# A change to a kernel

A Trainium2 kernel in Tile. Each change is traced through the code before it is run; then its result is given, and at the end why.

## The inputs

From the reference program:

~~~python
D_MODEL = 1024
BATCH = 1
SEQ = 1024
DEPTH = 1
CHUNK = 128
GM_GROUPS = 8
GM_WIDTH = 512
GM_GROUP_DIM = GM_WIDTH // GM_GROUPS
N_HEADS = 8
N_KV_HEADS = 2
HEAD_DIM = 64
Q_PER_KV = N_HEADS // N_KV_HEADS
Q_WIDTH = N_HEADS * HEAD_DIM
KV_WIDTH = N_KV_HEADS * HEAD_DIM
WINDOW = 128
BLOCK = 128
N_BRANCH = 2
D_FF = ((-(-8 * D_MODEL // 3) + 255) // 256) * 256
IN_WIDTH = 2 * GM_WIDTH + Q_WIDTH + 2 * KV_WIDTH + N_BRANCH * D_MODEL
N_MOD = 6
EPS = 1e-6
NEG_INF = -1e30
kernel_name = "hybrid_gmlp_swa_alibi_adaln_encoder"
_drawn_inputs = setup_inputs
def setup_inputs(seed: int = 0) -> dict:
    key = jax.random.key(seed)
    ks = jax.random.split(key, 20)
    f32 = jnp.float32
    def nrm(k, shape, scale):
        return jax.random.normal(k, shape, f32) * scale
    def gain(k, shape):
        return 1.0 + 0.02 * jax.random.normal(k, shape, f32)
    L, D = DEPTH, D_MODEL
    return {
        "x": nrm(ks[0], (BATCH, SEQ, D), 1.0),
        "c": nrm(ks[1], (BATCH, D), 1.0),
        "w_ada": nrm(ks[2], (L, D, N_MOD * D), 0.5 * D ** -0.5),
        "b_ada": nrm(ks[3], (L, N_MOD * D), 0.02),
        "norm1_g": gain(ks[4], (L, D)),
        "w_in": nrm(ks[5], (L, D, IN_WIDTH), D ** -0.5),
        "gm_v_g": gain(ks[6], (L, GM_WIDTH)),
        "gm_w_s": nrm(ks[7], (L, GM_GROUPS, CHUNK, CHUNK), CHUNK ** -0.5),
        "gm_b_s": gain(ks[8], (L, GM_GROUPS, CHUNK)),
        "q_norm_g": gain(ks[9], (L, HEAD_DIM)),
        "k_norm_g": gain(ks[10], (L, HEAD_DIM)),
        "attn_sink": nrm(ks[11], (L, N_HEADS), 0.5),
        "w_a": nrm(ks[12], (L, GM_WIDTH, D), GM_WIDTH ** -0.5),
        "w_b": nrm(ks[13], (L, Q_WIDTH, D), Q_WIDTH ** -0.5),
        "w_o": nrm(ks[14], (L, D, D), D ** -0.5),
        "norm2_g": gain(ks[15], (L, D)),
        "w_ffn_in": nrm(ks[16], (L, D, 2 * D_FF), D ** -0.5),
        "w_ffn_out": nrm(ks[17], (L, D_FF, D), D_FF ** -0.5),
    }
def setup_inputs(seed=0):
    import zlib
    import numpy as np
    out = dict(_drawn_inputs(seed))
    spreads = {}
    factors = {'b_ada': 2.792,
     'norm1_g': 8.0,
     'gm_v_g': 8.0,
     'gm_b_s': 8.0,
     'q_norm_g': 8.0,
     'k_norm_g': 8.0,
     'attn_sink': 8.0,
     'norm2_g': 8.0}
    for name, (base, spread) in spreads.items():
        noise = np.random.default_rng([zlib.crc32(name.encode()), seed]).standard_normal(out[name].shape)
        drawn = base * np.exp(spread * noise) if base else spread * noise
        out[name] = __import__('jax').numpy.asarray(drawn.astype(out[name].dtype))
    for name, factor in factors.items():
        out[name] = (out[name] * factor).astype(out[name].dtype)
    return out
~~~

## The kernel

This version passes the check below. Parts that the changes do not touch are left out, as marked.

~~~python
from contextlib import ExitStack
import concourse.bass as bass
import concourse.tile as tile
from concourse import mybir
from concourse.masks import make_identity
from concourse._compat import with_exitstack
F32 = mybir.dt.float32
F32R = mybir.dt.float32r
BF16 = mybir.dt.bfloat16
AF = mybir.ActivationFunctionType
ALU = mybir.AluOpType
AX = mybir.AxisListType
PSUM = bass.MemoryType.PSUM
P = 128
D = 1024
S = 1024
KT = D // P
HALF = 512
NT = HALF // P
NB = S // P
GW = 512
GROUPS = 8
HD = 64
NH = 8
NKV = 2
QPK = NH // NKV
DFF = 2816
NF = DFF // P
EPS = 1e-6
NEG = -1e30
UNIT = 1024
FA, FB, FC = 2, 1, 4
# ... lines 33 to 39 stand in the diff
    WAIT = {"V": 0.08, "A": 0.08, "T": 0.4, "G": 0.1, "load": 3.5, "pair": 4.8, "row": 4.6, "none": 0.0, "store": 4.0}
    def __init__(self):
        self.ops, self.last, self.users = [], {}, {}
    def add(self, eng, cost, fn, reads=(), writes=()):
        n = len(self.ops)
        deps = set()
        for r in reads:
            if r in self.last:
                deps.add(self.last[r])
        for w in writes:
            deps.update(self.users.get(w, ()))
            if w in self.last:
                deps.add(self.last[w])
        for r in reads:
            self.users.setdefault(r, []).append(n)
        for w in writes:
            self.last[w], self.users[w] = n, []
        self.ops.append((eng, self.COST[cost], fn, deps, self.WAIT.get(cost, self.WAIT.get(eng))))
    def order(self, free):
        n = len(self.ops)
        late = [1e9] * n
        t = 0.0
        for i, (eng, cost, *_) in enumerate(self.ops):
            if eng == "T":
# ... lines 64 to 71 left out
        while len(start) < n:
            best = None
            for e, q in queues.items():
                for i in q[:1] if e in "TD" else q:
                    deps = self.ops[i][3]
                    if all(j in done for j in deps):
                        at = max([now[e]] + [done[j] for j in deps])
                        key = (max(at, now[e] + 0.3), late[i], i)
                        if best is None or key < best[0]:
                            best = (key, e, i, at)
            _, e, i, at = best
            queues[e].remove(i)
            start[i] = at
            now[e] = at + self.ops[i][1]
            done[i] = now[e] + self.ops[i][4]
        return sorted(range(n), key=lambda i: (start[i], i))
    def run(self, free):
        for i in self.order(free):
            if self.ops[i][2] is not None:
                self.ops[i][2]()
@with_exitstack
def kernel_body(
    ctx: ExitStack,
# ... lines 95 to 100 stand in the diff
    w_ada2: bass.AP,
    w_u: bass.AP,
    w_v: bass.AP,
    w_q: bass.AP,
    w_kv: bass.AP,
    w_ga: bass.AP,
    w_gb: bass.AP,
    w_s: bass.AP,
    w_ab: bass.AP,
    w_o: bass.AP,
    w_gate: bass.AP,
    w_up: bass.AP,
    w_out: bass.AP,
    outT: bass.AP,
):
    nc = tc.nc
    in_order = [False]
    class Engine:
        def __init__(self, eng):
            self.eng = eng
        def __getattr__(self, name):
            f = getattr(self.eng, name)
            def call(*args, **kw):
# ... lines 124 to 128 left out
    V, A, G, T = (Engine(e) for e in (nc.vector, nc.scalar, nc.gpsimd, nc.tensor))
# ... lines 130 to 136 left out
    dram = ctx.enter_context(tc.tile_pool(name="dram", bufs=1, space=bass.MemoryType.DRAM))
    psum = ctx.enter_context(pool("psum", 4, space=PSUM))
# ... lines 139 to 143 left out
        return psum.tile([P, 512], F32, tag="mm", name=nm("mm"))
    def at_bank():
        return psum.tile([P, 512], F32, tag="at", name=nm("at"))
# ... lines 147 to 163 left out
    def load(dst, src):
        ins = nc.sync.dma_start(dst, src)
        if not manual[0]:
            tc.keep_in_program_order(ins)
# ... lines 168 to 178 left out
    def raw_unit(src, halves=False):
        r = wpool.tile([P, UNIT], F32, tag="raw", name=nm("raw"))
        if halves:
            load(r.rearrange("p (h c) -> p h c", h=2),
                 src.rearrange("(h a) (b c) -> (a b) h c", h=2, b=2))
        else:
            load(r, src)
# ... lines 186 to 191 left out
        (eng or V).tensor_tensor(l, r, h.bitcast(F32), op=ALU.subtract)
        return h, l
    def mm3(out, a, b, first, last):
        T.matmul(out, a[0], b[0], start=first, stop=False)
        T.matmul(out, a[0], b[1], start=False, stop=False)
        T.matmul(out, a[1], b[0], start=False, stop=last)
    ident = const.tile([P, P], F32, tag="ident", name="ident")
    make_identity(nc, ident)
    ones = const.tile([P, P], F32, tag="ones", name="ones")
    V.memset(ones, 1.0)
    zeros = const.tile([P, P], F32R, tag="zeros", name="zeros")
    V.tensor_scalar(zeros, ones, 0.0, None, op0=ALU.mult)
# ... lines 204 to 207 left out
    epsc = const.tile([P, 1], F32, tag="epsc", name="epsc")
    V.memset(epsc, EPS)
# ... lines 210 to 213 left out
    def load_cond():
        load(cc[:, :80], cols)
    def silu_rows():
        pcs = [at_bank() for _ in range(2)]
        for i in range(KT):
            T.transpose(pcs[i // 4][:, (i % 4) * P : (i % 4 + 1) * P],
# ... lines 220 to 232 left out
    def ada_dot(r, col, cast=None, then=None, dot=None):
        c1 = slice(col, col + 1)
        if dot is None:
            dot = acc_mod[:, c1]
            V.scalar_tensor_tensor(out=r, in0=r, scalar=1.0, in1=silu_c, op0=ALU.mult, op1=ALU.mult,
                                   accum_out=dot)
# ... lines 239 to 248 left out
        A.activation(mod[:, c1], dot, AF.Identity, bias=added[:, c1], scale=factor)
    def ada_pair(k):
        r = midt(F32, 2)
        if k > 3:
            load(r.rearrange("p a b -> p (a b)"), w_ada1[k])
        else:
            for i in range(2):
                load(r[:, i, :], blocks(w_ada1[k])[i])
        return r
    x1d = dram.tile([D, S], F32, tag="x1d", name="x1d")
    hd = dram.tile([2, D, HALF], F32, tag="hd", name="hd")
    cd = dram.tile([P, D], F32, tag="cd", name="cd")
    pd = dram.tile([2, KT, 2, P, HALF], F32, tag="pd", name="pd")
    md = dram.tile([2, PLAIN_GATES * P, HALF], F32, tag="md", name="md")
    NP = NF // 2
    wS = dram.tile([NP, P, 4 * HALF], F32, tag="wS", name="wS")
    tA = dram.tile([NP, P, 4 * HALF], F32, tag="tA", name="tA")
    tB = dram.tile([NP, P, 4 * HALF], F32, tag="tB", name="tB")
    sO = dram.tile([KT // 2, P, 4 * HALF], F32, tag="sO", name="sO")
    sF = dram.tile([READY, P, 4 * HALF], F32, tag="sF", name="sF")
    apool_ctx = ExitStack()
    apool = apool_ctx.enter_context(pool("apool"))
    attp = apool_ctx.enter_context(pool("attp", 6))
    silu_c = apool.tile([P, D], F32, tag="silu_c", name="silu_c")
    rows = apool.tile([P, GW + 2 * HD + NH], F32, tag="rows", name="rows")
    vgain, gq, gk = rows[:, :GW], rows[:, GW : GW + HD], rows[:, GW + HD : GW + 2 * HD]
    sinkb = rows[:, GW + 2 * HD :]
    gqk = apool.tile([P, HD], F32, tag="gqk", name="gqk")
    nsink = apool.tile([P, NH], F32, tag="nsink", name="nsink")
    bias = apool.tile([P, NH, 384], BF16, tag="bias", name="bias")
    def attention_constants():
        load(rows, rowv.partition_broadcast(P))
        tc.keep_in_program_order(V.scalar_tensor_tensor(
            out=gqk, in0=gq, scalar=HD ** -0.5, in1=gk, op0=ALU.mult, op1=ALU.mult))
        V.tensor_scalar(nsink, sinkb, -1.0, None, op0=ALU.mult)
    def bias_base():
        d0, d1 = tmp()[:, :384], tmp()[:, :384]
        G.iota(d0, pattern=[[1, 384]], base=-P, channel_multiplier=-1,
# ... lines 287 to 300 stand in the diff
    def keep_going(bank, one, zero, n):
        for _ in range(n):
            T.matmul(bank, zero, one.unsqueeze(1).to_broadcast([P, 4, P]), start=False, stop=False)
    def rstd(sums, n, r):
        ms = sm(5, "ms")
        V.tensor_scalar(ms[:, :n], sums, 1.0 / D, EPS, op0=ALU.mult, op1=ALU.add)
        G.tensor_tensor(r[:, :n], ms[:, :n], nhalf[:, :n], op=ALU.pow)
    def col_rstd(ss, n, r):
        pt = at_bank()
        for i in range(n):
            T.matmul(pt[:, i : i + 1], ss[:, i * P : (i + 1) * P], ones[:, 0:1], start=True, stop=True)
        rstd(pt[:, :n], n, r)
    def spread(r, n):
        bc = at_bank()
        for i in range(n):
            T.transpose(bc[:, i * P : (i + 1) * P], r[:, i : i + 1].to_broadcast([P, P]), ident)
        return bc[:, : n * P]
    def ss_tile():
        return small.tile([P, 640], F32, tag="ss", name=nm("ss"), bufs=1)
    rcol = [const.tile([P, 5], F32, tag=f"rcol{i}", name=f"rcol{i}") for i in range(4)]
    def sumsq(src, first, ss):
        if first:
            A.activation(ss, src, AF.Square)
        else:
            q = tmp()
            A.activation(q, src, AF.Square)
            V.tensor_tensor(ss, ss, q, op=ALU.add)
    def modulate(src, rb, k, sc, sh, hH, hL, dst):
        shift = mod[:, sh + k : sh + k + 1]
        V.scalar_tensor_tensor(out=dst, in0=src, scalar=mod[:, sc + k : sc + k + 1], in1=rb,
                               op0=ALU.mult, op1=ALU.mult)
        A.activation(hH, dst, AF.Identity, bias=shift)
        V.scalar_tensor_tensor(out=hL, in0=dst, scalar=shift, in1=hH.bitcast(F32),
                               op0=ALU.add, op1=ALU.subtract)
    def split(src, dh, dl, eng=None):
        A.copy(dh, src)
        (eng or V).tensor_tensor(dl, src, dh.bitcast(F32), op=ALU.subtract)
    def kv_norms(banks, n):
        ms = sm(10, "kms")
        i = 0
        for bk, w in banks:
            m = w // 256
            kk = tmp()[:, : 2 * P].rearrange("p (t c) -> p t c", c=P)
            A.activation(kk[:, :m, :], bk[:, :w].rearrange("p (t c) -> p t c", c=256)[:, :, :P],
                         AF.Square)
# ... lines 346 to 366 left out
    def k_transpose(i, kds):
        n = len(kds)
        pt = at_bank()
        for h in range(NKV):
            for a, kd in enumerate(kds):
                o = (h * n + a) * P
                T.transpose(pt[:, o : o + P], kd[:, h].rearrange("p a b -> p (a b)"), ident)
# ... lines 374 to 377 left out
    def q_norm(q):
        qq = tmp()
        A.activation(qq, q, AF.Square)
        ms = sm(NH, "qms")
        V.tensor_reduce(out=ms, in_=qq.rearrange("p (h d) -> p h d", d=HD), axis=AX.X, op=ALU.add)
        V.tensor_scalar(ms, ms, 1.0 / HD, EPS, op0=ALU.mult, op1=ALU.add)
        r = sm(NH, "qrs")
        G.tensor_tensor(r, ms, nhalf[:, :NH], op=ALU.pow)
        return r
    def q_mult(q, r):
        q3 = q.rearrange("p (h d) -> p h d", d=HD)
        V.tensor_tensor(q3, q3, r.unsqueeze(2).to_broadcast([P, NH, HD]), op=ALU.mult)
# ... lines 390 to 399 left out
    def q_transpose(qhls, qdst):
        for g, qhl in enumerate(qhls):
            pt = at_bank()
            for j in range(4):
                T.transpose(pt[:, j * P : (j + 1) * P].bitcast(F32R),
# ... lines 405 to 411 left out
    def scores(b, koff, kv, qs):
# ... lines 413 to 417 left out
        for j in range(QPK):
            h = kv * QPK + j
            ps = at_bank()
            T.matmul(ps[:, :n], qs[:, h, :], kbuf[:, 0, kv, kc], start=True, stop=False)
            T.matmul(ps[:, :n], qs[:, h, :], kbuf[:, 1, kv, kc], start=False, stop=True)
            lb = attp.tile([P, 384], F32, tag="lb", name=nm("lb"), bufs=8)[:, :n]
            V.tensor_tensor_reduce(
                out=lb, in0=ps[:, :n], in1=bias[:, h, c0 : c0 + n], op0=ALU.add,
                op1=ALU.min, scale=-1.0, scalar=nsink[:, h : h + 1], accum_out=nmx[:, j : j + 1],
# ... lines 427 to 429 left out
    def exps(lbs, nmx, es, kv):
        V.tensor_tensor(es, sinkb[:, kv * QPK : (kv + 1) * QPK], nmx, op=ALU.add)
        den = sm(QPK, "den")
        for j in range(QPK):
            act[0] = after(A.activation(lbs[j], lbs[j], AF.Exp, bias=nmx[:, j : j + 1], scale=-1.0,
                                        accum_out=den[:, j : j + 1]), act[0])
        act[0] = after(A.activation(es, es, AF.Exp), act[0])
        return den
    def normalise(lbs, es, den):
        V.tensor_tensor(den, den, es, op=ALU.add)
        V.reciprocal(den, den)
        for j in range(QPK):
            V.tensor_scalar(lbs[j], lbs[j], den[:, j : j + 1], None, op0=ALU.mult)
    def transposed(lbs):
        pts = []
        for c in range(0, lbs[0].shape[-1], P):
            pt = at_bank()
            for j in range(QPK):
                T.transpose(pt[:, j * P : (j + 1) * P], lbs[j][:, c : c + P], ident)
# ... lines 449 to 453 left out
    def values(b, koff, kv, pts, vts, i, oH, oL):
        lo = window(b, koff)[0]
        po = at_bank()
        for sb, pt in enumerate(pts):
            vt = vts[lo + sb]
            for e in range(2):
                T.matmul(po, vt[:, kv, :], pt[e], start=sb + e == 0,
# ... lines 461 to 476 left out
    def merged_sums(p):
        t = mid.tile([P, 2048], F32, tag="mid", name=nm("wo"))
        for i in range(2):
            load(t[:, i * UNIT : (i + 1) * UNIT], w_o[2 * p + i])
        a11, a12, a21, a22 = (t[:, i * HALF : (i + 1) * HALF] for i in range(4))
# ... lines 482 to 497 left out
    def ada_late(r, col, row):
        V.scalar_tensor_tensor(out=r, in0=r, scalar=1.0, in1=row, op0=ALU.mult, op1=ALU.mult,
                               accum_out=acc_mod[:, col : col + 1])
# ... lines 501 to 510 left out
    def ada_next(n, row=None):
        for i in range(n):
            col = ada_queue.pop(0)
            if row is None or i:
                r = raw_unit(w_ada2[col - GT1])
            else:
                r = fps[0].tile([P, UNIT], F32, tag="ru", name=nm("ru"))
                load(r, w_ada2[col - GT1])
            ada_late(r, col, silu_c if row is None else row)
    def ada_load():
        r = midt(F32, 2)
        for i in range(2):
            col = ada_queue.pop(0)
            load(r[:, i, :], w_ada2[col - GT1])
            ada_loaded.append((r[:, i, :], col))
    def halo_mod(xh, k):
        A.activation(xh[:, k, :], xh[:, k, :], AF.Identity, scale=mod[:, SC1 + k : SC1 + k + 1],
                     bias=mod[:, SH1 + k : SH1 + k + 1])
    def x_rows(hf, k):
        return xB[k * P : (k + 1) * P, :] if hf else xA[:, k * HALF : (k + 1) * HALF]
    def half(hf):
        base = hf * NT
        koff = 0 if hf == 0 else NT - 1
        if hf == 0:
            in_order[0] = True
# ... lines 536 to 542 stand in the diff
                     xA[:, k * HALF : (k + n) * HALF])
                if k == 2:
                    load_cond()
            hd_store = lambda q, f: f(
                hd[0, q * HALF : (q + 1) * HALF, :].rearrange("(a p) t -> p a t", p=P), xt2[q])
            r = ada_pair(0)
            wq0, wk0 = (wpool.tile([P, UNIT], F32, tag="raw", name=nm("raw")) for _ in range(2))
            r1 = midt(F32, 2)
            load(r1[:, 0, :], blocks(w_ada1[1])[0])
            wq_half, wk_half = (blocks(w[0]) for w in (w_q, w_kv))
            load(wq0[:, :512], wq_half[0])
            load(wk0[:, :512], wk_half[0])
            load(r1[:, 1, :], blocks(w_ada1[1])[1])
# ... lines 556 to 562 stand in the diff
            sqs = [midt(F32, 4) for _ in range(2)]
            sq = [sqs[k // 4][:, k % 4, :] for k in range(KT)]
            add = lambda i, j: V.tensor_tensor(sq[i], sq[i], sq[j], op=ALU.add)
            square = lambda k: A.activation(sq[k], xt[k], AF.Square)
            def square_dve(k):
                V.tensor_tensor(sq[k], xt[k], xt[k], op=ALU.mult)
            def column_sums(q, last=False):
                for i in range(NT):
                    T.matmul(total[:, i * P : (i + 1) * P], q[:, i * P : (i + 1) * P], ones,
                             start=False, stop=last and i == NT - 1)
            square(0)
            square(1)
            add(0, 1)
            square(2)
            A.activation(silu_col, ccol, AF.Silu)
            cond = silu_rows()
            column_sums(sq[0])
            square(3)
            ada_base(V)
            add(2, 3)
            column_sums(sq[2])
            square_dve(5)
            square(4)
            add(4, 5)
# ... lines 587 to 592 left out
            root = sm(5, "ms")
            A.activation(root[:, :NT], total.rearrange("p (a b) -> p a b", b=P)[:, :, 0], AF.Sqrt, scale=1.0 / D, bias=epsc)
            wq, wk = ([wpool.tile([P, UNIT], F32R, tag=x, name=nm(x)) for x in ("wh", "wl")]
                      for _ in range(2))
            ada_dot(r[:, 0, :], SC1)
            V.reciprocal(rcol[0][:, :NT], root[:, :NT])
# ... lines 599 to 604 left out
            for i in range(NT):
                T.transpose(rp[:, i * P : (i + 1) * P], rcol[0][:, i : i + 1].to_broadcast([P, P]), ident)
            tot4 = at_bank()
            dot1 = tot4[:, 2 * P : 3 * P]
            for i in range(KT):
                T.matmul(dot1, r1[:, 0, i * P : (i + 1) * P], silu_col[:, i : i + 1].to_broadcast([P, P]),
# ... lines 611 to 622 left out
        for k in range(KT):
            if hf == 0:
# ... lines 625 to 627 left out
                    r = ada_pair(k + 1) if k else r1
                V.scalar_tensor_tensor(
                    out=x, in0=x, scalar=mod[:, SC1 + k : SC1 + k + 1],
                    in1=rb if k else rp, op0=ALU.mult, op1=ALU.mult)
                A.activation(hH[k // 4][:, k % 4, :], x, AF.Identity, bias=sh)
                def low_part(w, w0, cs):
                    V.tensor_tensor(w[1][:, cs], w0[:, cs], w[0][:, cs].bitcast(F32), op=ALU.subtract)
                if k == 0:
                    first_cols, last_cols = slice(0, 512), slice(512, UNIT)
                    V.tensor_copy(wq[0][:, first_cols], wq0[:, first_cols])
                    low_part(wq, wq0, first_cols)
                    A.copy(wk[0][:, first_cols], wk0[:, first_cols])
                elif k == 1:
                    low_part(wk, wk0, first_cols)
                    low_part(wq, wq0, last_cols)
                elif k == 2:
                    low_part(wk, wk0, last_cols)
                if k:
                    for w, w0 in lows:
                        low_part(w, w0, slice(0, UNIT))
                lows = []
                if k == 0:
                    rb = ss_tile()[:, :HALF]
# ... lines 651 to 660 stand in the diff
                    for a in range(b.start, b.stop):
                        halo_mod(xh, a)
                    A.copy(hl4[:, b, :], xh[:, b, :])
                def halo_low(b):
                    V.tensor_tensor(hl4[:, b.start + KT : b.stop + KT, :], xh[:, b, :],
                                    hl4[:, b, :].bitcast(F32), op=ALU.subtract)
                def halo_products(b, wk):
                    for a in range(b.start, b.stop):
                        o = (a % 4) * 256
                        mm3(kps[NT], (hl4[:, a, :], hl4[:, KT + a, :]),
# ... lines 671 to 692 stand in the diff
                if k == 0:
                    A.copy(wq[0][:, last_cols], wq0[:, last_cols])
                elif k == 1:
# ... lines 696 to 705 stand in the diff
                        wk = w_next
                    else:
                        wq_next = w_next
                if k == KT - 2:
                    load(cd, silu_c)
                if k == KT - 1:
                    hd_store(0, load)
            elif k == 0:
                wq, wk = early.pop(0), early.pop(0)
            if hf == 1:
                if k in (0, 2, 4):
                    wq_raw = raw_unit(w_q[k // 2 + 1])
                if k == 2:
                    wk_raw = raw_unit(w_kv[1])
                if k == 4:
                    wk = unit(None, V, wk_raw)
                if k in (1, 3, 5):
                    wq_next = unit(None, V, wq_raw)
                for _ in range((0, 3, 3, 2, 2, 2, 2, 2)[k]):
                    ada_late(*ada_loaded.pop(0), silu_c)
                if k < 7:
                    ada_load()
            sts = [(hH[k // 4][:, k % 4, t * P : (t + 1) * P], hL[k // 4][:, k % 4, t * P : (t + 1) * P])
                   for t in range(NT)]
            ksts = sts if hf == 0 else sts[1:]
            oq, ok = (k % 2) * 512, (k % 4) * 256
            q_parts = [(qps[t], sts[t], wq, oq, 512, True, True) for t in range(NT)]
            k_parts = [(kps[t], ksts[t], wk, ok, 256, hf == 1, hf == 1 or t % 2)
                       for t in range(len(ksts))]
            for group in ((q_parts, k_parts) if hf == 1 and k == 4 else (q_parts + k_parts,)):
                if hf == 0:
                    if k == 4:
                        passes, late = [(e, q_parts) for e in range(3)], [(e, k_parts) for e in range(3)]
                    elif k == 0:
                        passes, late = [(0, group), (2, group), (1, q_parts)], [(1, k_parts)]
                    else:
                        passes, late = [(0, q_parts)] + late + [(0, k_parts), (1, group), (2, group)], []
                elif k == 0:
                    passes = [(e, part) for part in (q_parts[:3], q_parts[3:], k_parts) for e in (None, 2)]
# ... lines 745 to 764 stand in the diff
        if hf == 0:
            attention_constants()
            hd_store(1, ordered_store)
        vts = {}
        if hf == 1:
            G.tensor_copy(kbuf[:, :, :, 0 : 2 * P], kbuf[:, :, :, 3 * P : 5 * P].bitcast(F32))
            vts[0], vts[1] = halo_v[3], halo_v[4]
        qs = [midt(F32R, 16), midt(F32R, 16)]
        wvs = [unit(w_v[0], V)]
        in_order[0] = True
        qraw = midt(F32, 4)
# ... lines 776 to 787 stand in the diff
            for t in range(NT):
                cols = slice(t * P, (t + 1) * P)
                mm3(vps[t], (hH[k // 4][:, k % 4, cols], hL[k // 4][:, k % 4, cols]),
                     (wv[0][:, o : o + 512], wv[1][:, o : o + 512]), k == 0, k == KT - 1)
        srcs = [w_u[k] for k in range(4)] + [w_gb[0], w_ga[0], w_gb[1], w_ga[1], w_s]
        srcs += [w_ab[0], w_ab[1]]
        units = []
        ups = []
        gates0 = []
        due = [0]
        def prepare(eng=G):
            if srcs:
                units.append(unit(srcs.pop(0), eng))
        def begin_unit():
            r = raw_unit(srcs.pop(0))
            h, l = (wpool.tile([P, UNIT], F32R, tag=x, name=nm(x)) for x in ("wh", "wl"))
            A.copy(h, r)
            units.append((h, l))
            return lambda: V.tensor_tensor(l, r, h.bitcast(F32), op=ALU.subtract)
        def prepare_due():
            for _ in range(due[0]):
                prepare()
            due[0] = 0
        def gate_part(wg, pg, ks):
# ... lines 812 to 819 left out
        def u_filler(k, ts):
            wu = units[k // 2]
            if not ups:
                ups.extend(mm_bank() for _ in range(NT))
            o = (k % 2) * 512
            for t in ts:
                cols = slice(t * P, (t + 1) * P)
                mm3(ups[t], (hH[k // 4][:, k % 4, cols], hL[k // 4][:, k % 4, cols]),
                     (wu[0][:, o : o + 512], wu[1][:, o : o + 512]), k == 0, k == KT - 1)
            if k == KT - 1:
                for t in ts:
                    A.copy(ut[:, t, :], ups[t])
            if k % 2 and ts[-1] == NT - 1:
                due[0] += 1
        def gate_filler(i, ks):
            if ks[0] == 0:
                gates0.append(mm_bank())
            gate_part(units[4 + i], gates0[i], ks)
            if ks[-1] == KT - 1 and i < 2:
                due[0] += 1
        fillers = [(u_filler, k, (t, t + 1)) for k in range(KT) for t in (0, 2)]
        fillers += [(gate_filler, i, (k, k + 1)) for i in range(4) for k in range(0, KT, 2)]
        def fill(n):
            for _ in range(n):
                if fillers:
                    f = fillers.pop(0)
# ... lines 846 to 853 stand in the diff
        if hf == 0:
            halo_v.update(vts)
        v_product(1)
        wvs.append(unit(w_v[2], V))
        qr += [q_norm(qraw[:, t, :]) for t in range(2, NT)]
        kdt = mid.tile([P, 2048], F32, tag="mid", name=nm("kd")).rearrange(
            "p (t h a d) -> p t h a d", h=NKV, a=2, d=HD)
        scale_k = lambda ts: [k_scale(kraw[t], kr[:, 2 * t : 2 * t + 2], kdt[:, t]) for t in ts]
        turn_k = lambda t, n: k_transpose(t + 2 * hf, [kdt[:, i] for i in range(t, t + n)])
        scale_k((0, 1))
        v_product(2)
        q_mult(qraw[:, 0, :], qr[0])
        v_product(3)
        q0 = q_split(qraw[:, 0, :])
        turn_k(0, 2)
        scale_k(range(2, nkv))
        wvs.append(unit(w_v[3], V))
        q_mult(qraw[:, 1, :], qr[1])
        v_product(4)
        vH = midt(F32R, GROUPS)
        vL = midt(F32R, GROUPS)
        ut = midt(F32, NT)
        oH = midt(F32R, 4)
        oL = midt(F32R, 4)
# ... lines 878 to 884 left out
        for t in range(NT):
# ... lines 886 to 889 left out
            if t < NT - 1:
# ... lines 891 to 893 left out
                if t == NT - 2:
                    A.activation(sm(QPK, "es"), ones[:, :QPK], AF.Exp)
                    sc = q_step(0)
                v_product(5 + t)
# ... lines 898 to 913 left out
        for s in range(nw):
# ... lines 915 to 933 left out
            if s == nw - 1:
                for vg in vgs:
                    act[0] = after(A.activation(vg, vg, AF.Gelu_apprx_tanh), act[0])
                for t, vg in enumerate(vgs[:3]):
                    V.tensor_tensor_reduce(
                        out=stream("hs"), in0=vg, in1=vg, op0=ALU.mult, op1=ALU.add,
                        scale=1.0, scalar=0.0, accum_out=vr[:, t : t + 1])
# ... lines 941 to 943 left out
            if s == nw - 1:
                A.activation(stream("hs"), vgs[3], AF.Square, accum_out=vr[:, 3:])
# ... lines 946 to 955 left out
        for t, vg in enumerate(vgs):
            cs = slice(t * HD, (t + 1) * HD)
            v3 = vg.rearrange("p (g d) -> p g d", d=HD)
            A.activation(vH[:, :, cs], v3, AF.Identity, scale=vr[:, t : t + 1])
# ... lines 960 to 984 left out
        def gate_act(pg):
            sg = tmp()
            A.activation(sg, pg, AF.Tanh, scale=0.5)
# ... lines 988 to 990 left out
        for ct in range(4):
            pt = at_bank()
            for t in range(NT):
                T.transpose(pt[:, t * P : (t + 1) * P], ut[:, t, ct * P : (ct + 1) * P], ident)
# ... lines 995 to 1000 left out
        for d in range(KT):
# ... lines 1002 to 1019 left out
            if hf == 1 and d < 3:
                for t, h, q in (tokens_raw[:2], tokens_raw[2:3], tokens_raw[3:])[d]:
                    load(t, hd[h, q * HALF : (q + 1) * HALF, :].rearrange("(a p) t -> p a t", p=P))
            wab = wabs[d]
            ms = []
            for j, (o, br) in enumerate(((512, (oH, oL)), (0, (gH, gL)))):
# ... lines 1026 to 1030 left out
                if hf == 0 and (d, j) == (4, 1):
                    col_rstd(ssn, NT, rcol[1])
                if hf == 0 and (d, j) == (5, 0):
                    rb = spread(rcol[1], NT)
# ... lines 1035 to 1055 left out
            if d < 4:
                if d == 0:
                    ssn = ss_tile()[:, :HALF]
                    xs = [midt(F32, 4), midt(F32, 4)]
                    for q in range(2):
                        load(xs[q], xB[q * HALF : (q + 1) * HALF, :].rearrange("(a p) t -> p a t", p=P))
# ... lines 1062 to 1065 left out
            if d == 4:
                h_next.extend([[hid(), hid()], [hid(), hid()]])
# ... lines 1068 to 1077 left out
    Q = HALF
# ... lines 1079 to 1081 left out
        V.tensor_tensor(l, src, h.bitcast(F32), op=ALU.subtract)
# ... lines 1083 to 1095 left out
    def tokens_begin():
        x0, x1, m0, m1 = (midt(F32, 4) for _ in range(4))
        tokens_raw.extend(((m0, 1, 0), (x0, 0, 0), (x1, 0, 1), (m1, 1, 1)))
# ... lines 1099 to 1107 left out
        def t2_sum(k):
# ... lines 1109 to 1111 left out
            A.activation(b22h[:, k, :], x1[:, k, :], AF.Identity, bias=shift(k + 4))
# ... lines 1113 to 1180 left out
    def multiply(w, part, t, o, first):
        for k in range(4):
# ... lines 1183 to 1185 left out
            for j, (p, q) in enumerate(((h, x), (h, y), (l, x))):
                T.matmul(o, p, q, start=first and k + j == 0, stop=k == 3 and j == 2,
                         skip_group_check=True)
    def gate_products(hH, hL):
# ... lines 1190 to 1192 left out
        def load_p(d):
            out = {}
            if d < KT:
                for hf in (0, 1):
                    for g in (0, 1):
                        t = out[hf, g] = stream("xs" if hf else "hs")
                        load(t, pd[hf, d, g])
# ... lines 1200 to 1203 left out
        tokens.extend(tokens_late)
# ... lines 1205 to 1208 left out
        def ready_load(f):
            t = mid.tile([P, 2048], F32, tag="mid", name=nm("rf"))
            for i, w in enumerate((w_gate, w_up)):
                load(t[:, i * UNIT : (i + 1) * UNIT], w[f])
            ready.append(t)
        def ready_sum(f, n):
            t = ready[f]
            a11, a12, a21, a22 = (t[:, i * HALF : (i + 1) * HALF] for i in range(4))
            out, a, b = ((a22, a21, a22), (a21, a11, a21), (a11, a22, a11), (a12, a11, a12))[n]
            V.tensor_tensor(out, a, b, op=ALU.add)
            if n == 3:
                for i, q in enumerate((a11, a22, a12, a21)):
                    store(sF[f][:, i * HALF : (i + 1) * HALF], q)
# ... lines 1222 to 1227 left out
        for d in GD:
            banks = {}
            for i, (u, part, t, b, first) in enumerate(STEPS):
# ... lines 1231 to 1295 left out
                if i == 1:
                    V.tensor_tensor(s, bank, s, op=ALU.add)
                    A.activation(s, s, AF.Tanh, scale=0.5)
                elif i == 4:
                    V.tensor_tensor(c22, bank, c22, op=ALU.add)
                    A.activation(c22, c22, AF.Tanh, scale=-0.5)
# ... lines 1302 to 1304 left out
                elif i == 5:
                    V.tensor_tensor(v, bank, v, op=ALU.add)
                    A.activation(v, v, AF.Tanh, scale=0.5)
                    if d == KT - 1:
                        t1_low(1)
                elif i == 6:
                    c21 = tmp()
                    A.activation(c21, bank, AF.Tanh, scale=-0.5)
# ... lines 1313 to 1319 left out
    def out_products(merged):
# ... lines 1321 to 1333 left out
        add = plan.add
# ... lines 1335 to 1341 left out
            add("V", "v512", lambda: V.tensor_tensor(t[1][:, k, :], src[:, k, :],
                                                     t[0][:, k, :].bitcast(F32), op=ALU.subtract),
                [f"{sname}{k}", f"{name}h{k}"], [f"{name}l{k}"])
# ... lines 1345 to 1364 left out
        def fetch(key, parts):
            r = f"raw{count['raw'] % 3}"
            count["raw"] += 1
            def go():
                tiles[key] = wpool.tile([P, UNIT], F32, tag="raw", name=nm("raw"))
                for cs, src in parts:
                    load(tiles[key][:, cs], src)
            add("D", "load" if len(parts) == 1 else "pair", go, [], [r])
            return r
        def make(key, parts, to=None):
# ... lines 1375 to 1384 left out
            add("V", "v1024", lambda: split_low(tiles[key], *units[key]), [r, w + "h"], [w + "l"])
            names[key] = w
        names, fetched = {}, {}
        lo_, hi_, all_ = slice(0, HALF), slice(HALF, UNIT), slice(0, UNIT)
        def need(kind, p):
            if kind == "0":
                make((kind, p), [(all_, w_o[2 * p])])
            elif kind == "B":
                make((kind, p), [(cs, w_o[2 * (p + i) + 1][:, HALF:]) for i, cs in enumerate((lo_, hi_))])
            else:
                i = "AC".index(kind)
                make((kind, p), [(cs, sO[p][:, (2 * j + i) * HALF : (2 * j + i + 1) * HALF])
# ... lines 1397 to 1404 left out
        def product(p, name):
# ... lines 1406 to 1414 left out
            add("T", "mm", go, [w + "h", w + "l"] + [f"{t}{x}{k}" for x in "hl" for k in KS],
                ["b" + str(p) if b == "b" else "a" + str(p)])
        def accumulate(get, tn, p, b, sc, d, through=False):
            bank = f"{'b' if b == 'b' else 'a'}{p}"
            if through:
# ... lines 1420 to 1422 left out
                def copy():
                    tiles[key] = tmp()
                    A.activation(tiles[key], banks[p, b], AF.Identity, scale=sc[:, d : d + 1])
# ... lines 1426 to 1438 left out
        def square(get, tn, hf, d):
            if hf not in seen:
                seen.add(hf)
                def go():
                    sq[hf] = ss_tile()[:, :HALF]
                    A.activation(sq[hf], get(), AF.Square)
                add("A", "a512", go, [tn], ["ss"])
            else:
# ... lines 1447 to 1449 left out
                def go():
                    tiles[key] = tmp()
                    A.activation(tiles[key], get(), AF.Square)
                add("A", "a512", go, [tn], [q])
                add("V", "v512", lambda: V.tensor_tensor(sq[hf], sq[hf], tiles[key], op=ALU.add),
                    [q], ["ss"])
            add("G", "store", lambda: store(x1d[d * P : (d + 1) * P, hf * HALF : (hf + 1) * HALF], get()),
# ... lines 1457 to 1460 left out
        for p in range(NPAIR):
            add("D", "load", lambda p=p: load(c11[p], x_rows(0, 2 * p)), [], [f"c{p}"])
# ... lines 1463 to 1476 left out
        def new_rows(hf, q, old):
# ... lines 1478 to 1481 left out
            add("D", "none", go, [], [f"{old}{k}" for k in KS] + [f"{'gh'[hf]}{d}" for d in range(4 * q, 4 * q + 4)])
            for d in range(4 * q, 4 * q + 4):
                if hf or d % 2:
                    add("D", "row", lambda d=d: load(row(hf, d), x_rows(hf, d)), [], [rn(hf, d)])
        def even_rows(q):
            for d in (4 * q, 4 * q + 2):
                add("D", "row", lambda d=d: load(row(0, d), x1d[d * P : (d + 1) * P, :HALF]),
# ... lines 1489 to 1497 left out
        for n, (p, name) in enumerate(second):
# ... lines 1499 to 1507 left out
            elif n == 7:
                add("D", "none", new_firsts, [], [f"T2{x}{k}" for x in "hl" for k in KS]
# ... lines 1510 to 1527 left out
        def col_sums():
            norm["pt"] = at_bank()
            for i in range(NT):
                T.matmul(norm["pt"][:, i : i + 1], sq[0][:, i * P : (i + 1) * P], ones[:, 0:1],
                         start=True, stop=True)
        def root_ms():
            norm["ms"] = sm(5, "ms")
            V.tensor_scalar(norm["ms"][:, :NT], norm["pt"][:, :NT], 1.0 / D, EPS, op0=ALU.mult, op1=ALU.add)
        def root():
            G.tensor_tensor(rcol[2][:, :NT], norm["ms"][:, :NT], nhalf[:, :NT], op=ALU.pow)
        def spread_out():
            norm["rb"] = spread(rcol[2], NT)
# ... lines 1540 to 1546 left out
        def norm_high(k):
            x, hi, _, shift = second_norm(k)
            A.activation(hi, x, AF.Identity, bias=shift)
# ... lines 1550 to 1554 left out
        for n, (p, name) in enumerate(third):
            product(p, name)
            if n == 0:
                add("T", "few", col_sums, ["ss"], ["pt"])
                add("V", "small", root_ms, ["pt"], ["ms"])
                add("G", "pow", root, ["ms"], ["rcol"])
            elif n == 1:
                add("T", "few", spread_out, ["rcol"], ["rb"])
# ... lines 1563 to 1576 left out
        for q in range(2):
            add("T", "mm", None, [f"h{x}{k}" for x in "hl" for k in range(4 * q, 4 * q + 4)]
                + [names["g", 0] + x for x in "hl"], [])
        add("T", "few", None, ["ss"], [])
        plan.run({"V": 4.9, "A": 3.6, "T": 0.0})
        sums.extend((sq[0], sq[1]))
        early.extend(units[k, i] for k in "fg" for i in range(2))
# ... lines 1584 to 1715 left out
        V.tensor_tensor(out, a, b, op=ALU.add)
# ... lines 1717 to 1722 left out
        V.scalar_tensor_tensor(out=x[:, k, :], in0=x[:, k, :], scalar=mod[:, SC2 + col : SC2 + col + 1],
                               in1=rb, op0=ALU.mult, op1=ALU.mult)
# ... lines 1725 to 1729 left out
    def t2_sum(k):
        V.scalar_tensor_tensor(out=X0[:, k, :], in0=X1[:, k, :], scalar=SHA(k + 4),
                               in1=X0[:, k, :], op0=ALU.add, op1=ALU.add)
        A.activation(T2[0][:, k, :], X0[:, k, :], AF.Identity, scale=-1.0)
    def t2_low(k):
        V.scalar_tensor_tensor(out=T2[1][:, k, :], in0=X0[:, k, :], scalar=-1.0,
                               in1=T2[0][:, k, :].bitcast(F32), op0=ALU.mult, op1=ALU.subtract)
    def t34_sum(q, k):
        m = h2m[q][:, k, :]
        V.scalar_tensor_tensor(out=m, in0=X0[:, k, :], scalar=SHA(k + 4 * q), in1=m,
                               op0=ALU.subtract, op1=ALU.subtract)
# ... lines 1741 to 1743 left out
        V.scalar_tensor_tensor(out=t[1][:, k, :], in0=X1[:, k, :], scalar=SHA(k + 4),
                               in1=t[0][:, k, :].bitcast(F32), op0=ALU.add, op1=ALU.subtract)
    def b22_high(k):
        A.activation(BLK["B22"][0][:, k, :], X1[:, k, :], AF.Identity, bias=SHA(k + 4))
# ... lines 1748 to 1782 left out
    def prepare(to, n=99):
# ... lines 1784 to 1822 left out
    with tc.manual_schedule():
# ... lines 1824 to 1836 left out
        col_rstd(sums[1], NT, rcol[3])
# ... lines 1838 to 1842 left out
        rb = spread(rcol[3], NT)
# ... lines 1844 to 1857 left out
        for f, i in steps:
# ... lines 1859 to 1887 left out
            if f >= EARLY:
# ... lines 1889 to 1891 left out
                if e < NP and p == 5:
                    later.extend(lambda e=e, p=p: out_sums(e, p) for p in range(4))
# ... lines 1894 to 1904 left out
        def load_acc(q, hf):
            acc[q][hf] = midt(F32, 4)
            pool_dma(acc[q][hf], x1d[q * HALF : (q + 1) * HALF, hf * HALF : (hf + 1) * HALF]
                .rearrange("(a p) t -> p a t", p=P))
        def load_first_acc(d):
            if d == 0:
                acc[0][0] = midt(F32, 4)
            dma(acc[0][0][:, d, :], x1d[d * P : (d + 1) * P, :HALF])
        def put(q, hf, d, cs=slice(0, Q)):
            (dma if (q, hf) == (0, 1) else pool_dma)(
                outT[(4 * q + d) * P : (4 * q + d + 1) * P, hf * HALF + cs.start : hf * HALF + cs.stop],
# ... lines 1916 to 1955 left out
        def step_mm(n, d, cs=slice(0, Q), out=None):
# ... lines 1957 to 1962 left out
            for j, (p, q) in enumerate(((0, 0), (0, 1), (1, 0))):
                T.matmul(o[:, cs], w[p][:, ds], w[q][:, ts], start=opens and j == 0,
# ... lines 1965 to 2009 left out
def _layout(inputs):
# ... lines 2011 to 2014 left out
    def tm(w, kk):
        k, n = w.shape
        return w.reshape(k // 128 // kk, kk, 128, n).transpose(0, 2, 1, 3).reshape(-1, 128, kk * n)
    def col(v):
        return v.reshape(-1, 128).T
    a = {k: np.asarray(v) for k, v in inputs.items()}
    x = a["x"][0]
    xt = x.T
    w_in = a["w_in"][0]
    w_b = a["w_b"][0].reshape(2, 4, 64, 1024).transpose(1, 0, 2, 3).reshape(512, 1024)
    w_f = a["w_ffn_in"][0]
    ada = a["w_ada"][0].T.reshape(6, 8, 128, 1024)
    ada1 = ada[[1, 0]].transpose(1, 2, 0, 3).reshape(8, 128, 2048)
    ada1[1, :, :1024] = ada[1, 1].reshape(128, 8, 128).transpose(2, 1, 0).reshape(128, 1024)
    def two_blocks(w):
        n = w.shape[1] // 2
        return np.concatenate([w[:, :n], w[:, n:]]).reshape(w.shape)
    for k in range(4):
        ada1[k] = two_blocks(ada1[k])
    w_q, w_kv = tm(w_in[:, 1024:1536], 2).copy(), tm(w_in[:, 1536:1792], 4).copy()
    for w in (w_q, w_kv):
        w[0] = two_blocks(w[0])
    out = {
# ... lines 2038 to 2043 stand in the diff
                                a["attn_sink"][0]]),
        "w_ada1": ada1,
        "w_ada2": ada[2:].reshape(32, 128, 1024),
        "w_u": tm(w_in[:, 0:512], 2),
        "w_v": tm(w_in[:, 512:1024], 2),
        "w_q": w_q,
        "w_kv": w_kv,
        "w_ga": ft(w_in[:, 1792:2816]),
        "w_gb": ft(w_in[:, 2816:3840]),
        "w_s": a["gm_w_s"][0].transpose(2, 0, 1).reshape(128, 1024),
        "w_ab": np.concatenate([ft(a["w_a"][0]), ft(w_b)], axis=2),
        "w_o": ft(a["w_o"][0]),
        "w_gate": ft(w_f[:, :2816]),
        "w_up": ft(w_f[:, 2816:]),
        "w_out": a["w_ffn_out"][0].reshape(22, 128, 1024),
    }
    return {k: np.ascontiguousarray(v) for k, v in out.items()}
def kernel(**inputs):
    import numpy as _np
    import concourse.bacc as _bacc
    import concourse.tile as _tile
    from concourse import mybir as _mybir
    from concourse.bass_utils import run_bass_kernel_spmd as _run
# ... lines 2067 to 2076 left out
    return _np.ascontiguousarray(got.T)[None]
~~~

## The check

Each version is built for the chip and then run in the instruction-level simulator with its race detector on. The run must end, and the outputs must be finite and agree with the reference within bounds. A version can fail by a data race, a semaphore race, a deadlock, NaN or inf, wrong values, a read of memory that it has not written, or a refusal by the build. The simulator fills memory that was never written with NaN and refuses most reads of bytes that still belong to an earlier tile. Tile gives a tile its slot at its first write; tiles of one tag take their slots in the order in which the code first writes them, while other ready work may be reordered; a deadlock over slots is found when the kernel is built. The race detector takes semaphore waits and drains, with what follows from them, as order. Queue order serves between TensorE's matmuls and transposes, except in the row-tile case below; on another engine it does not order a compute instruction's write after an earlier compute instruction's read, whatever the distance. It also counts as data races, when nothing orders them, two engines on one PSUM bank and 32-partition quadrant, reads included; two matmuls from different row tiles of one tiling mode into one bank and quadrant; and two Pool instructions in which different Q7 cores both read or both write the same 16 partitions, the cores being counted from each operand's start partition. A wait on an engine's compute instruction covers its earlier compute instructions. Most reads of SBUF or PSUM bytes last written under another tensor's name are refused, padding included.

## Change 1, to the kernel above

~~~diff
--- before.py
+++ after.py
@@ -33,7 +33,8 @@
 PLAIN_GATES = 2
 READY = 2
 ZEROS = (9, 1)
-BIAS = 4
+BIAS = 2
+FAR = 1e33
 class Plan:
     COST = {"v512": 0.6, "v1024": 1.14, "p512": 0.66, "a512": 0.52, "a1024": 0.95, "small": 0.2,
             "load": 0.4, "pair": 0.8, "row": 0.4, "none": 0.0, "store": 0.6, "mm": 2.72, "few": 0.45, "pow": 1.5}
@@ -95,6 +96,7 @@
     tc: tile.TileContext,
     xA: bass.AP,
     xB: bass.AP,
+    xT: bass.AP,
     cols: bass.AP,
     rowv: bass.AP,
     w_ada1: bass.AP,
@@ -287,14 +289,16 @@
                allow_small_or_imprecise_dtypes=True)
         V.tensor_scalar(d1, d0, -1.0, None, op0=ALU.mult)
         V.tensor_tensor(d0, d0, d1, op=ALU.max)
-        V.tensor_scalar(d1, d0, float(P), NEG, op0=ALU.is_gt, op1=ALU.mult)
-        return d0, d1
-    def build_bias(d0, d1, heads):
-        for h in heads:
-            V.scalar_tensor_tensor(
-                out=bias[:, h, :], in0=d0, scalar=-(2.0 ** -(h + 1)), in1=d1, op0=ALU.mult,
-                op1=ALU.add,
-            )
+        V.tensor_scalar(d1, d0, float(P), FAR, op0=ALU.is_gt, op1=ALU.mult)
+        V.tensor_tensor(d0, d0, d1, op=ALU.add)
+        return d0
+    def build_bias(dist):
+        for h in range(NH):
+            slope = -(2.0 ** -(h + 1))
+            if h < BIAS:
+                A.mul(bias[:, h, :], dist, slope)
+            else:
+                V.tensor_scalar(bias[:, h, :], dist, slope, None, op0=ALU.mult)
     kbuf = apool.tile([P, 2, NKV, 5 * P], F32R, tag="kbuf", name="kbuf")
     def open_bank(bank, one, zero):
         T.matmul(bank, zero, one.unsqueeze(1).to_broadcast([P, 4, P]), start=True, stop=False)
@@ -536,7 +540,7 @@
             xt2 = [midt(F32, 4) for _ in range(2)]
             xt = [xt2[k // 4][:, k % 4, :] for k in range(KT)]
             halo = midt(F32, 16)
-            xh, qh = halo[:, :KT, :], halo[:, KT:, :]
+            xh, rows_h = halo[:, :KT, :], halo[:, KT:, :].rearrange("p a b -> p (a b)")
             hl4 = midt(F32R, 16)
             for k, n in ((0, 2), (2, 2), (4, 2), (6, 1), (7, 1)):
                 load(xt2[k // 4][:, k % 4 : k % 4 + n, :].rearrange("p a b -> p (a b)"),
@@ -556,7 +560,7 @@
             load(wq0[:, 512:], wq_half[1])
             base_bias = bias_base()
             A.activation(sm(QPK, "es"), ones[:, :QPK], AF.Silu)
-            build_bias(*base_bias, range(BIAS))
+            build_bias(base_bias)
             total = at_bank()
             open_bank(total, zeros, zeros)
             keep_going(total, zeros, zeros, ZEROS[0])
@@ -651,10 +655,6 @@
                     A.copy(rb, rp)
                     kbk.append(at_bank())
                     kps = [kbk[t // 2][:, (t % 2) * 256 : (t % 2 + 1) * 256] for t in range(nkv)]
-                elif k == 2:
-                    A.activation(qh, xh, AF.Square)
-                elif k == 3:
-                    A.activation(root[:, NT:], tot4[:, 0:1], AF.Sqrt, scale=1.0 / D, bias=epsc)
                 def halo_four(b):
                     V.tensor_tensor(xh[:, b, :], xh[:, b, :],
                                     tot4[:, P : 2 * P].unsqueeze(1).to_broadcast([P, 4, P]), op=ALU.mult)
@@ -671,22 +671,21 @@
                             [w[:, o : o + 256] for w in wk], a == 0, a == KT - 1)
                 fours = slice(0, 4), slice(4, 8)
                 if k == KT // 2:
+                    wk_halo = wk
+                elif k == KT - 2:
+                    load(rows_h, xT[:P, :])
+                    load(xh.rearrange("p a b -> p (a b)"), xA[:, KT * HALF :])
+                elif k == KT - 1:
                     halo_four(fours[0])
-                    wk_halo = wk
-                elif k == KT - 1:
-                    halo_four(fours[1])
                 src = w_kv[1] if k == 4 else w_q[(k + 1) // 2] if k % 2 and k < KT - 1 else None
                 if src is not None:
                     raw = raw_unit(src)
                     w_next = [wpool.tile([P, UNIT], F32R, tag=x, name=nm(x)) for x in ("wh", "wl")]
                 if k == 1:
                     load(wk0[:, 512:], wk_half[1])
-                    load(xh.rearrange("p a b -> p (a b)"), xA[:, KT * HALF :])
                 cast = (w_next[0], raw) if src is not None else None
                 if k < KT - 1:
                     ada_dot(r[:, 0, :], SC1 + k + 1, cast, dot=None if k else dot1[:, :1])
-                if k == 3:
-                    V.reciprocal(rcol[0][:, NT:], root[:, NT:])
                 V.scalar_tensor_tensor(out=hL[k // 4][:, k % 4, :], in0=x, scalar=sh,
                                        in1=hH[k // 4][:, k % 4, :].bitcast(F32),
                                        op0=ALU.add, op1=ALU.subtract)
@@ -696,10 +695,13 @@
                     A.copy(wk[0][:, last_cols], wk0[:, last_cols])
                 if k < KT - 1:
                     ada_dot(r[:, 1, :], SH1 + k + 1)
-                if k == KT - 1:
-                    build_bias(*base_bias, range(BIAS, NH))
-                if k in (KT // 2, KT - 1):
-                    halo_low(fours[k == KT - 1])
+                if k == KT - 2:
+                    A.activation(rows_h, rows_h, AF.Square, accum_out=root[:, NT:])
+                    A.activation(root[:, NT:], root[:, NT:], AF.Sqrt, scale=1.0 / D, bias=epsc)
+                    V.reciprocal(rcol[0][:, NT:], root[:, NT:])
+                elif k == KT - 1:
+                    halo_low(fours[0])
+                    halo_four(fours[1])
                 if src is not None:
                     lows.append((w_next, raw))
                     if k == 4:
@@ -745,20 +747,15 @@
                 else:
                     passes = ((None, group), (2, group))
                 for p, (e, part) in enumerate(passes):
-                    if (hf, k, p) == (0, 2, 1):
-                        for a in range(KT):
-                            T.matmul(tot4[:, 0:1], qh[:, a, :], ones[:, 0:1], start=a == 0, stop=a == KT - 1)
-                    elif (hf, k, p) == (0, 3, len(passes) - 1):
+                    if (hf, k, p) == (0, KT - 2, len(passes) - 1):
                         T.transpose(tot4[:, P : 2 * P], rcol[0][:, NT:].to_broadcast([P, P]), ident)
                     for ps, st, w, o, n, first, last in part:
                         for e1 in ((0, 1) if e is None else (e,)):
                             T.matmul(ps, st[e1 // 2], w[e1 % 2][:, o : o + n],
                                      start=k + e1 == 0 and first,
                                      stop=bool(k == KT - 1 and e1 == 2 and last))
-            if hf == 0 and k == KT // 2:
+            if hf == 0 and k == KT - 1:
                 halo_products(fours[0], wk_halo)
-            if hf == 0 and k == KT - 1:
-                halo_products(fours[1], wk)
             if k % 2 == 1 and k < KT - 1:
                 wq = wq_next
         in_order[0] = False
@@ -776,12 +773,14 @@
         for t in range(NT):
             (V.tensor_copy if t % 2 else A.copy)(qraw[:, t, :], qps[t])
         kraw, banks = [], []
-        for b in range(3):
+        def copy_k(b):
             w = 512 if hf == 0 and b < 2 else 256
             r = attp.tile([P, 512], F32, tag="pt", name=nm("kraw"), bufs=6)
             (V.tensor_copy if b % 2 else A.copy)(r[:, :w], kbk[b][:, :w])
             banks.append((r, w))
-            kraw += [r[:, i : i + 256] for i in range(0, w, 256)]
+            kraw.extend(r[:, i : i + 256] for i in range(0, w, 256))
+        for b in range(2 + hf):
+            copy_k(b)
         def v_product(k):
             wv = wvs[k // 2]
             o = (k % 2) * 512
@@ -846,8 +845,13 @@
                     f[0](*f[1:])
         vps = [mm_bank() for _ in range(NT)]
         wvs.append(unit(w_v[1], V))
+        if hf == 0:
+            halo_low(fours[1])
+        v_product(0)
+        if hf == 0:
+            halo_products(fours[1], wk)
+            copy_k(2)
         kr = kv_norms(banks, nkv)
-        v_product(0)
         qr = [q_norm(qraw[:, t, :]) for t in range(2)]
         for t in range(nkv):
             vts[t + 2 * hf] = v_tile(kraw[t][:, P : 2 * P])
@@ -2038,6 +2042,7 @@
         "xA": np.concatenate([xt[:, t].reshape(8, 128, -1).transpose(1, 0, 2).reshape(128, -1)
                               for t in (slice(0, 512), slice(512, 640))], axis=1),
         "xB": xt[:, 512:],
+        "xT": x[512:],
         "cols": np.concatenate([col(a["b_ada"][0]), col(a["norm1_g"][0]), col(a["norm2_g"][0]),
                                 a["gm_b_s"][0].T, col(a["c"][0])], axis=1),
         "rowv": np.concatenate([a["gm_v_g"][0], a["q_norm_g"][0], a["k_norm_g"][0],
~~~

### Trace

1. The hunks in order.
- Constants: `BIAS` 4 to 2, new `FAR = 1e33`.
- New DRAM argument `xT`.
- `bias_base` returns one distance tile; `build_bias` writes all of `bias` at once, two heads on ScalarE and six on VectorE.
- `qh` becomes `rows_h`, the second half of `halo` as [128, 1024].
- The column-0 sum in `tot4`, the `qh` squares and the k=3 Sqrt and reciprocal go.
- Halo loads move to k=6; `halo_four(fours[0])` and `halo_low(fours[0])` to k=7; `halo_four(fours[1])` behind them in k=7, before its passes.
- The transpose into `tot4[:, P:2P]` moves from k=3 to k=6.
- `halo_products(fours[0])` moves from the end of k=4 to the end of k=7. The second four go after `v_product(0)`.
- `copy_k` replaces the loop; for hf=0 bank 2 is copied late.
- `_layout` adds `x[512:]`.

2. Bias values. `V.tensor_scalar(d1, d0, float(P), FAR, op0=ALU.is_gt, op1=ALU.mult)` gives 0 or 1e33, and the add gives |d| up to 128 or about 1e33. Head 0 multiplies by -0.5 and gives -5e32; head 7 multiplies by -1/256 and gives about -3.9e30. Both are finite in BF16. Integers to 128 times a power of two are exact in 8 significant bits. Does a huge value overflow later? `scores` takes `in0 + bias` with scale -1, about +5e32, and a minimum, which ignores large entries. `exps` computes exp(-lb + nmx), which is 0. No square of it appears. `A.mul` reads an fp32 SBUF tile and writes SBUF BF16, legal on ScalarE. `build_bias(base_bias)` covers h = 0..7, and the second call is gone with its definition's ranges. This closes.

3. Row statistic. `load(rows_h, xT[:P, :])` puts tokens 512..639 on partitions, 1024 features each. `halo[:, KT:, :]` is 8 x 128 contiguous elements, so the shapes match. `xh` takes `xA[:, KT * HALF :]`, which `_layout` fills from `slice(512, 640)`: the same tokens. Square with `accum_out=root[:, NT:]` gives the sum in column 4 of the five. Sqrt with `scale=1.0 / D, bias=epsc` and `V.reciprocal(rcol[0][:, NT:], root[:, NT:])` give the rstd. Does the accumulator add to stale bytes? The same form fills `den` and `vr[:, 3:]`, freshly allocated tiles that no printed line clears, and those would be NaN in the simulator if it added. The Square to Sqrt step on ScalarE is a read-after-write on `root`; it is an ordinary tracked tile, so the semaphore is generated. `root` now lives to k=6; no printed line between asks for another `sm(5, "ms")`.

4. Transpose. At (0, 6, last pass) `T.transpose(tot4[:, P : 2 * P], rcol[0][:, NT:]...)` comes in code after the k=6 reciprocal. It yields token j's rstd in column j on every partition. The Trainium skill's PSUM page says a first_mm write clears `has_written` bits over the bank and quadrants. Is a group open in `tot4`? Its printed matmul users are `dot1`, read at k=0, and the removed column 0. Accumulating q and k groups are in other banks. `halo_four` reads `tot4` at k=7 as the single PSUM input beside SBUF `xh`. This closes.

5. Halo products. At k=7 the order is `halo_four(fours[0])` (multiply, `halo_mod`, high copy), `halo_low(fours[0])`, `halo_four(fours[1])`, then the products for a = 0..3 with `wk_halo`. Is `wk_halo` the first unit? `wk_halo = wk` at k=4 runs before `wk = w_next` in the same trip, so it is w_kv[0]. All `mod` columns SC1+a and SH1+a for a ≤ 7 exist: the last was made at k=6. After the loop `halo_low(fours[1])` writes lows 4..7 before `halo_products(fours[1], wk)` with w_kv[1]. a=0 starts and a=7 stops, in kbk[2] alone; `v_product(0)` between them is in mm banks, so no bit is cleared under the open group.

6. PSUM slots. In the at tag four slots are held: kbk[0], kbk[1], `tot4`, kbk[2]. kbk[2] is first written at the end of k=7, when `total` and `rp` have their last printed reads behind them. The live count is 4 of 4, as at the old k=4 where kbk[0], kbk[1], `tot4` and kbk[2] also coexisted. After the loop kbk[0] and kbk[1] are copied, and no printed at bank is asked for before `copy_k(2)`. `vps` takes mm slots that `qraw` copies release. No cycle.

7. Weight slots, the longest new lifetime. wh/wl first writes: wq0, wk0, w_q[1] (k=1), w_q[2] (k=3), w_kv[1] (k=4), w_q[3] (k=5), w_v[0], w_v[1]. w_q[1] is last read at k=3. At k=5 wk0 (new), w_q[2] and w_kv[1] are held as w_q[3] is first asked for: 4 pairs wanted, where the old code had 3. Would three slots be all there are? That would still run: w_q[3] would wait for the k=5 products, the last readers of w_q[2], and they do not need w_q[3]. The `wpool` depth is left out. With four, w_q[3] takes w_q[1]'s slot, released by TensorE work already queued. After the loop only w_kv[1], w_v[0], w_v[1] are live: 3.

8. Mid slots. `halo` is now first written at k=6, not k=1, and `hl4` at k=7, not k=4. `halo` lasts through `halo_low(fours[1])`, `hl4` through the second products. At k=6 live: two xt2, the ada pairs, `halo`; the squares are finished. After the loop: `halo`, `hl4`, `qraw` and possibly the second xt2 in its store. That is below the opening, where two xt2, r, r1 and two `sqs` coexist. `kdt` has its printed writes after the halo is released. The sync queue order puts the w_ada1[7] pair before `rows_h`, so no load waits behind one that needs it.

9. Late copy. For hf=0, `range(2 + hf)` copies banks 0 and 1, giving four `kraw` entries; `copy_k(2)` adds the fifth of width 256 before `kv_norms(banks, nkv)` and the `kraw[t]` reads. For hf=1, three banks are copied at once with `w = 256`, as before. ScalarE alone reads kbk[2], after the TensorE stop, through a tracked dependence. The names `fours`, `halo_low` and `halo_products` are bound in the hf=0 trips and used only under `if hf == 0`.

10. Arguments. `xT` stands between `xB` and `cols` in both signature and dict, and is 512 x 1024 fp32. The wrapper's binding lines are left out. Nothing printed conflicts.

11. Weighing. No printed line yields an unordered access, an unwritten read or a wrong value. The riskiest access is w_q[3]'s first write at k=5 with `wk_halo` still held. A slot deadlock is the residual risk. The forecast is a pass.

Verdict before the run: it passes the check (chance of passing: 80 in 100).

### Result

The version passed the check. It also gave the right result on a Trainium2 chip.

## Why change 1 passed

A near version read memory that it had not written, or went out of bounds:

~~~text
RuntimeError: Attempt to read data for psum tensor at_25_239 (id: 7) accessed memory that's potentially conflicting with
  - at_12_161 (line 148, id: 1)
~~~

From that version to this one:

~~~diff
--- before.py
+++ after.py
@@ -748,5 +748,5 @@
                     passes = ((None, group), (2, group))
                 for p, (e, part) in enumerate(passes):
-                    if (hf, k, p) == (0, KT - 1, 0):
+                    if (hf, k, p) == (0, KT - 2, len(passes) - 1):
                         T.transpose(tot4[:, P : 2 * P], rcol[0][:, NT:].to_broadcast([P, P]), ident)
                     for ps, st, w, o, n, first, last in part:
~~~

The easiest place to break is the moved broadcast of the halo rstd. `halo_four(fours[0])` now stands under `elif k == KT - 1`, ahead of that trip's `for p, (e, part) in enumerate(passes)`. It multiplies `xh` by `tot4[:, P : 2 * P]`, so the transpose that fills those columns must come in an earlier trip. `(hf, k, p) == (0, KT - 2, len(passes) - 1)` puts it in the last pass of k = 6. It follows `V.reciprocal(rcol[0][:, NT:], root[:, NT:])` of the same trip and precedes the k = 7 read, and Tile derives its waits from that order.

The near version differs only in that condition: `(0, KT - 1, 0)` emits the transpose inside k = 7, after `halo_four(fours[0])`. The read then meets columns no instruction has written under that tile's name. In the printed lines only `dot1`, in columns 2P to 3P of `tot4`, had been written. The message says a read of PSUM tensor `at_25_239` touched memory conflicting with `at_12_161`. Likely the first is `tot4` and the second the slot's former tile; neither name is tied to a variable in print. The rule, from the check and the message, is that most reads of bytes last written under another tensor's name are refused.

The trace in hindsight. The forecast was right. Step 4 decided it: transpose after the k = 6 reciprocal, `halo_four` at k = 7. It did not say that `halo_four(fours[0])` precedes the pass loop inside k = 7, which makes the last pass of k = 6 the latest place for the line: the very next pass is too late. Step 11 ranked the `w_q[3]` slot as riskiest, while the near run broke on `tot4`. Step 7 rested on the unseen `wpool` depth and step 10 on hidden wrapper lines; the pass settles that the weight slots suffice and that `xT` is bound. It also settles the `mid` slots of step 8 and, with the chip's right result, the accumulator form in step 3.

To carry over. When a producer and its consumer move to other trips of an unrolled loop, write out the order of statements inside the shared trip. The write must precede the read in the code, because Tile orders accesses by that order and will not bring a later write forward.
